# Transformer block: decayed causal attention, gated depthwise convolution, and MLP

A Trainium2 kernel in raw Bass, and a series of changes to it. Each change is traced through the code, then its result is given.

The kernel runs attention with a learned per-key decay beside a gated 31-tap convolution, mixes the two and applies an MLP to 512 tokens behind 16 meta tokens. Weights arrive as numbered chunks in four raw slots; `high` on ACT and `low` split each into two float32r parts in two slots, and PE multiplies the parts into PSUM. Heads go in pairs over steps (s, k): while PE projects pair k, it scores the eight head-and-query-block units of pair k - 1 and transposes and multiplies out each one step later, with row maxima on the Vector engine and exponentials on ACT. Convolution taps fill the Vector engine's spare time, and Pool builds constants, moves decay rows and sums the convolution. Only counting semaphores order the engines; inside hardware loops a count becomes `it * per + k`.

## The inputs

The reference program's inputs, by name, type and shape:

~~~text
x: float32 [1, 512, 1024]
meta_tokens: float32 [16, 1024]
norm_mix_gain: float32 [1, 1024]
w_in: float32 [1, 1024, 7184]
b_forget: float32 [1, 16]
w_attn_out: float32 [1, 1024, 1024]
b_glu: float32 [1, 2048]
conv_dw_w: float32 [1, 31, 1024]
conv_dw_b: float32 [1, 1024]
conv_ln_gain: float32 [1, 1024]
conv_ln_bias: float32 [1, 1024]
w_conv_out: float32 [1, 1024, 1024]
b_conv_out: float32 [1, 1024]
w_out: float32 [1, 1024, 1024]
norm_mlp_gain: float32 [1, 1024]
w_mlp_up: float32 [1, 1024, 4096]
w_mlp_down: float32 [1, 4096, 1024]
final_norm_gain: float32 [1024]
~~~

## The kernel

This version passes the check below. Parts that the changes do not touch are left out, as marked.

~~~python
from contextlib import ExitStack
import concourse.bass as bass
from concourse import mybir
F32 = mybir.dt.float32
F32R = mybir.dt.float32r
ALU = mybir.AluOpType
ACT = mybir.ActivationFunctionType
AX_X = mybir.AxisListType.X
P = 128
D = 1024
KT = D // P
NT = 512
META = 16
T = NT + META
H = 16
HD = 64
PAIRS = H // 2
QT = NT // P
TAPS = 31
HALF = T // 2
FF = 4 * D
BLOCKS = FF // D
RMS_EPS = 1e-6
LN_EPS = 1e-5
MASKED = 1.0e30
O_Q, O_K, O_V, O_F = 0, D, 2 * D, 3 * D
O_GLU = O_F + H
O_GA = O_GLU + 2 * D
O_GC = O_GA + D
PAD = TAPS - 1 - META
UW = PAD + T
TAPS_EARLY = 7
TAPS_MID = 1
TAPS_LATE = TAPS - TAPS_EARLY - TAPS_MID
TAPS_STEP = (3, 3, 3, 3, 3, 3, 2, 3)
MID_STEP = (0, 0, 2, 2, 0, 0, 2, 2)
assert sum(TAPS_STEP) == TAPS_LATE and sum(MID_STEP) == KT * TAPS_MID
SQ_POOL = 5
RAW = 4
SPLIT = 2
N_F = 0
N_GLU = 1
N_PAIR = N_GLU + 2 * KT
N_GC = N_PAIR + 4 * PAIRS
N_AO = N_GC + KT
N_CO = N_AO + KT
N_WO = N_CO + KT
N_MLP = N_WO + KT
N_ALL = N_MLP + 2 * KT * BLOCKS
R_BGV = TAPS
R_BGS = TAPS + 1
R_CB = TAPS + 2
R_LG = TAPS + 3
R_LB = TAPS + 4
R_CO = TAPS + 5
R_G2 = TAPS + 6
NR = TAPS + 7
def build(nc, x, meta_tokens, norm_mix_gain, w_in, b_forget, w_attn_out, b_glu, conv_dw_w, conv_dw_b,
# ... lines 59 to 61 left out
    with ExitStack() as ctx:
        def sb(name, shape, dt=F32):
            return ctx.enter_context(nc.sbuf_tensor(name, shape, dt))
        def sem(name):
            return ctx.enter_context(nc.semaphore(name))
# ... lines 67 to 82 left out
        pT_meta = sb("pT_meta", [META, 2, P])
        o_sb = sb("o_sb", [P, 2, QT * P])
        nmax = sb("nmax", [P, 8])
        rsum = sb("rsum", [P, 8])
        rinv = sb("rinv", [P, 8])
        ident = sb("ident", [P, P])
        mask = sb("mask", [P, T])
        ones = sb("ones", [P, 1])
        mean_w = sb("mean_w", [P, P])
        prm = sb("prm", [P, KT * NR])
        eps_rms = sb("eps_rms", [P, 1])
        eps_ln = sb("eps_ln", [P, 1])
        bf = sb("bf", [H, 1])
        ss = sb("ss", [P, QT + 1])
        sd = sb("sd", [P, QT + 1])
        rstd = sb("rstd", [P, QT + 1])
        with ExitStack() as pairs_only:
            k_a, k_b, q_a, q_b = (pairs_only.enter_context(nc.sbuf_tensor(name, [P, 2, 2, width], F32R))
# ... lines 101 to 104 left out
        decay_dram = nc.dram_tensor("decay_dram", (2, H * T), F32R, kind="Internal").ap()
        pj = ctx.enter_context(nc.psum_tensor("pj", [P, 2, 1024], F32))
        pS = ctx.enter_context(nc.psum_tensor("pS", [P, 1024], F32))
        pTO = ctx.enter_context(nc.psum_tensor("pTO", [P, 1024], F32))
# ... lines 109 to 125 left out
        dec_rows = prob[0:H, :, :].bitcast(F32R)
        def count(k, it=None, per=0):
            return k if it is None else it * per + k
        def wait(eng, signal, k, it=None, per=0):
            if it is None and k <= 0:
                return
            assert k > 0
            eng.wait_ge(signal, count(k, it, per))
        def par(row, m):
            return prm[:, ds(m * NR + row, 1)]
        def feat(buf, m):
            return buf[:, ds(m * NT, NT)]
        def feat_in(buf, m):
            return buf[:, ds(m * T, NT)]
        def conv_gate(m):
            return u[:, ds(m * UW, NT)]
        AT = 512 - HALF
        def prod(c, width=NT):
            return pj[:, c % 2, AT:AT + T] if width == T else pj[:, c % 2, 0:NT]
        HALVES = ((N_ALL - 2, 0), (N_ALL - 1, 0), (N_ALL - 2, 1), (N_ALL - 1, 1))
        HT = NT // 2
        def half_prod(c, h):
            return pj[:, c % 2, 512 * h:512 * h + HT]
        def y_psum(t):
            return (pS[:, :], pTO[:, :], pj[:, 1, :], pj[:, 0, :])[t]
        def in_cols(buf, t):
            view = buf[:, :].rearrange("p (m t) -> p m t", t=T)
            return view[:, :, 0:META] if t == QT else view[:, :, META + t * P:META + (t + 1) * P]
        ORDER = (QT,) + tuple(range(QT))
        def in_psum(t):
            if t == QT:
                return pj[:, 1, 0:KT * META].rearrange("p (m t) -> p m t", t=META)
            return (pS[:, :], pTO[:, :], pj[:, 1, :], pS[:, :])[t].rearrange("p (m t) -> p m t", t=P)
        def scores(q):
            nk = META + P * (q + 1)
            at = (0, 512, 0, AT)[q]
            return pS[:, at:at + nk]
# ... lines 163 to 175 left out
        s_g1 = sem("s_g1")
        s_again = sem("s_again")
        s_x = [sem(f"s_x{t}") for t in range(QT + 1)]
        s_par = sem("s_par")
        s_bf = sem("s_bf")
        s_const = sem("s_const")
        s_one = sem("s_one")
        s_pT = sem("s_pT")
        s_ss = sem("s_ss")
        s_sd = sem("s_sd")
        s_rstd = sem("s_rstd")
        s_xs = sem("s_xs")
        s_xT = sem("s_xT")
# ... lines 189 to 255 left out
            def load(src, c, it=None, per=4):
                if it is not None or c >= RAW:
                    wait(sp, s_hi, c - RAW + 1, it, per)
                    wait(sp, s_lo, c - RAW + 1, it, per)
                sp.dma_start(raw[:, c % RAW, :].rearrange("p (k n) -> p k n", n=P), src).then_inc(s_raw[c % RAW], 16)
            def columns(w, col, rows=None):
                src = w[0][:, ds(col, P)] if rows is None else w[0][rows, ds(col, P)]
                return src.rearrange("(k p) n -> p k n", p=P)
# ... lines 264 to 301 left out
        def _(pool):
            nc.gpsimd.memset(eps_rms[:, :], RMS_EPS).then_inc(s_const, 1)
            nc.gpsimd.memset(ident[:, :], 0.0).then_inc(s_const, 1)
            nc.gpsimd.memset(mask[:, :], 0.0).then_inc(s_const, 1)
            nc.gpsimd.memset(ones[:, :], 1.0).then_inc(s_const, 1)
            nc.gpsimd.memset(mean_w[:, :], 1.0 / D).then_inc(s_const, 1)
            nc.gpsimd.memset(eps_ln[:, :], LN_EPS).then_inc(s_const, 1)
            pool.wait_ge(s_const, 6)
            nc.gpsimd.affine_select(out=ident[:, :], in_=ident[:, :], compare_op=ALU.not_equal, fill=1.0,
                                    base=0, pattern=[[-1, P]], channel_multiplier=1).then_inc(s_const, 1)
            nc.gpsimd.affine_select(out=mask[:, T - P:T], in_=mask[:, T - P:T], compare_op=ALU.is_ge, fill=MASKED,
                                    base=0, pattern=[[-1, P]], channel_multiplier=1).then_inc(s_const, 1)
            for r0, rows, src in ((0, TAPS, conv_dw_w[0]), (R_BGV, 2, b_glu[0].rearrange("(a d) -> a d", d=D)),
                                  (R_CB, 1, conv_dw_b), (R_LG, 1, conv_ln_gain), (R_LB, 1, conv_ln_bias),
                                  (R_CO, 1, b_conv_out), (R_G2, 1, norm_mlp_gain)):
                pool.dma_start(prow[r0:r0 + rows, :], src).then_inc(s_par, 16)
            pool.dma_start(bf[:, :], b_forget.rearrange("a h -> h a")).then_inc(s_bf, 16)
            pool.wait_ge(s_f, 9)
            for part in range(2):
                pool.dma_start(decay_dram[part, :].rearrange("(h t) -> h t", t=T),
                               dec_rows[:, part, :]).then_inc(s_decw, 16)
            pool.wait_ge(s_decw, 32)
            def rows_back(pair, slot):
                pool.dma_start(k_b[HD:HD + 2, slot, :, :].rearrange("p h t -> p (h t)"),
                               decay_dram[:, ds(pair * (2 * T), 2 * T)]).then_inc(s_dec[slot], 16)
            rows_back(0, 0)
            rows_back(1, 1)
            nc.gpsimd.memset(conv_sum[:, :], 0.0).then_inc(s_csum, 1)
            def add_conv(m, it=None):
                wait(pool, s_conv, KT * (TAPS_EARLY + TAPS_MID) + TAPS_LATE * (m + 1), it, 2 * TAPS_LATE)
                wait(pool, s_csum, m + 1, it, 2)
                nc.gpsimd.tensor_tensor(conv_sum[:, :], conv_sum[:, :], feat(cv, count(m, it, 2)), ALU.add).then_inc(s_csum, 1)
            with pool.Fori(0, PAIRS // 2 - 1) as it:
                for slot in range(2):
                    pool.wait_ge(s_S, it * 16 + 8 * (slot + 1))
                    rows_back(it * 2 + (slot + 2), slot)
                    add_conv(slot, it)
            add_conv(KT - 2)
            add_conv(KT - 1)
            pool.wait_ge(s_S, 8 * PAIRS)
            nc.gpsimd.memset(sq_sum, 0.0).then_inc(s_sqsum, 1)
            for m in range(SQ_POOL):
                pool.wait_ge(s_sq, m + 1)
                pool.wait_ge(s_sqsum, m + 1)
                nc.gpsimd.tensor_tensor(sq_sum, sq_sum, prob[:, m % 2, 0:NT], ALU.add).then_inc(s_sqsum, 1)
        @block.scalar
        def _(act):
            A = nc.scalar.activation
            def high(c, it=None, per=4):
                wait(act, s_raw[c % RAW], 16 * (c // RAW + 1), it, 16 * per // RAW)
                wait(act, s_mm, c - SPLIT + 1, it, per)
                A(w_hi[:, c % SPLIT, :], raw[:, c % RAW, :], ACT.Copy).then_inc(s_hi, 1)
            act.dma_start(x_meta, meta_tokens[:, :]).then_inc(s_x[QT], 16)
            act.wait_ge(s_const, 1)
            A(sd[:, 0:1], eps_rms[:, :], ACT.Sqrt).then_inc(s_sd, 1)
            act.wait_ge(s_sd, 1)
            def token_root(i, t):
                n = P if t < QT else META
                src = x_tok[:, t, :] if t < QT else x_meta
                act.wait_ge(s_x[t], 16)
                wait(act, s_ss, i)
                A(junk[0:n, 0:D], src, ACT.Square, accum_out=ss[0:n, t:t + 1]).then_inc(s_ss, 1)
                act.wait_ge(s_ss, i + 1)
                A(sd[0:n, t:t + 1], ss[0:n, t:t + 1], ACT.Sqrt, bias=eps_rms[0:n, :], scale=1.0 / D).then_inc(s_sd, 1)
            def in_high(i, t):
                act.wait_ge(s_xT, i + 1)
                A(in_cols(in_hi, t), in_psum(t), ACT.Copy).then_inc(s_inhi, 1)
            for i, t in enumerate(ORDER):
                token_root(i, t)
                if 2 <= i <= 3:
                    in_high(i - 2, ORDER[i - 2])
                if i == 3:
                    high(0)
                    in_high(2, ORDER[2])
            for i in (3, 4):
                in_high(i, ORDER[i])
            high(1)
            act.wait_ge(s_pT, 1)
            A(prm[:, :], pTO[:, 512:512 + KT * NR], ACT.Copy).then_inc(s_sig, 1)
            act.wait_ge(s_sig, 1)
            high(2)
            act.wait_ge(s_f, 2)
            A(f_e, f_e, ACT.Abs).then_inc(s_f, 1)
            act.wait_ge(s_f, 3)
            A(f_e, f_e, ACT.Exp, scale=-1.0).then_inc(s_f, 1)
            act.wait_ge(s_f, 4)
            A(f_e, f_e, ACT.Ln, bias=ones[0:H, 0:1]).then_inc(s_f, 1)
            with act.Fori(0, KT // 2) as it:
                for j in range(2):
                    m = it * 2 + j
                    act.wait_ge(s_mm, it * 4 + (N_GLU + 2 * j + 1))
                    act.wait_ge(s_u, it * 2 + (j + 1))
                    A(vT[:, :], prod(N_GLU + 2 * j, T), ACT.Sigmoid, bias=par(R_BGS, m)).then_inc(s_sig, 1)
                    high(N_GLU + 2 * j + 2, it)
                    high(N_GLU + 2 * j + 3, it)
            act.wait_ge(s_f, 7)
            A(dec_rows[:, 0, :], f_m, ACT.Copy).then_inc(s_f, 1)
            def softmax(s, k, it=None):
                U = 8 * k + s
                wait(act, s_max, U + 1, it, 16)
                nk = META + P * (s % QT + 1)
                A(prob[:, s % 2, 0:nk], prob[:, s % 2, 0:nk], ACT.Exp, bias=nmax[:, s:s + 1], scale=-1.0,
                  accum_out=rsum[:, s:s + 1]).then_inc(s_exp, 1)
            def probs_real(s, k, it=None):
                U = 8 * k + s
                wait(act, s_T, U + 1, it, 16)
                wait(act, s_pv, U - 1, it, 16)
                nr = P * (s % QT + 1)
                A(pT_meta[:, s % 2, :], pO7[0:META, 0:P], ACT.Copy).then_inc(s_pm, 1)
                A(pT[:, s % 2, 0:nr], pT6[:, 0:nr], ACT.Copy).then_inc(s_pr, 1)
            def out_high(k, it=None):
                wait(act, s_oT, k + 1, it, 2)
                A(feat(mid_hi, count(k, it, 2)), pT6, ACT.Copy).then_inc(s_ohi, 1)
            def pair_step(s, k, it=None):
                c = N_PAIR + 4 * k + s // 2
                if s % 2 == 0 and c > N_PAIR:
                    wait(act, s_mm, c, it, 8)
                if s == 0 and k > 0:
                    A(feat(ga, count(k - 1, it, 2)), prod(c - 1), ACT.Copy).then_inc(s_gev, 1)
                if s == 2:
                    if k == 0:
                        act.wait_ge(s_u, KT + 1)
                    wait(act, s_vT, 2 * k, it, 4)
                    A(vT[:, :], prod(c - 1, T), ACT.Copy).then_inc(s_vev, 1)
                if s in (4, 6):
                    dst, width, scale, done = (q_a, NT, -HD ** -0.5, s_qh) if s == 4 else (k_a, T, 1.0, s_kh)
                    for h in range(2):
                        A(dst[0:HD, k % 2, h, :], prod(c - 1, width)[h * HD:(h + 1) * HD, :], ACT.Copy,
                          scale=scale).then_inc(done, 1)
                attention_step(s, k, it)
                if s == 4:
                    wait(act, s_qh, 2 * k + 2, it, 4)
                    A(q_b[0:HD, k % 2, :, :], q_a[0:HD, k % 2, :, :].bitcast(F32), ACT.Copy).then_inc(s_dup, 1)
                if s == 6:
                    wait(act, s_kh, 2 * k + 2, it, 4)
                    A(k_a[HD:P, k % 2, :, :], k_a[0:HD, k % 2, :, :].bitcast(F32), ACT.Copy).then_inc(s_dup, 1)
                if s % 2 == 0 and c > N_PAIR:
                    high(c + 1, it, 8)
                if s == 4:
                    wait(act, s_vT, 2 * k + 1, it, 4)
                    A(v_real[:, k % 2, :], pT6, ACT.Copy).then_inc(s_v, 1)
                if s == 5:
                    wait(act, s_vT, 2 * k + 2, it, 4)
                    A(v_meta[:, k % 2, :], pT6[0:META, 0:P], ACT.Copy).then_inc(s_v, 1)
            def attention_step(s, k, it=None):
                if s == 0 and k >= 2:
                    probs_real(7, k - 2, it)
                if s > 0 and 1 <= k <= PAIRS:
                    probs_real(s - 1, k - 1, it)
                if 1 <= k <= PAIRS:
                    softmax(s, k - 1, it)
                if s == 2 and k >= 2:
                    out_high(k - 2, it)
# ... lines 455 to 461 left out
            for k in (PAIRS, PAIRS + 1):
                for s in range(8):
                    c = N_PAIR + 4 * k + s // 2
                    if s % 2 == 0:
                        act.wait_ge(s_mm, c)
                        if c == N_GC:
                            A(feat(ga, KT - 1), prod(c - 1), ACT.Copy).then_inc(s_gev, 1)
                        else:
                            m = c - 1 - N_GC
                            act.wait_ge(s_conv, KT * (TAPS_EARLY + TAPS_MID) + TAPS_LATE * (m + 1))
                            A(conv_gate(m), prod(c - 1), ACT.Copy).then_inc(
                                s_gev if c < N_AO - 1 else s_ev, 1)
# ... lines 474 to 491 left out
            def conv_high(m):
                act.wait_ge(s_s, m + 1)
                A(feat_in(in_hi, m), feat(cv, m), ACT.Copy).then_inc(s_chi, 1)
# ... lines 495 to 513 left out
            for m in range(KT):
                high(N_WO + m + 1)
                act.wait_ge(s_rT, m + 1)
                A(feat(res, m), pT6 if m % 2 == 0 else pO7, ACT.Copy).then_inc(s_res, 1)
                act.wait_ge(s_ev, N_WO + m - N_AO + 3)
                wait(act, s_hacc, m)
                A(prob[:, m % 2, 0:NT], feat(res, m), ACT.Square).then_inc(s_hsq, 1)
                A(feat_in(in_hi, m), feat(res, m), ACT.Copy, scale=par(R_G2, m)).then_inc(s_ghi, 1)
            def mlp(k, it=None, last=False):
                for j in range(KT):
                    c = N_MLP + 2 * KT * k + j
                    if not (k == 0 and j == 1):
                        high(c + 1, it, 2 * KT)
                    if k == 0 and j == 0:
                        act.wait_ge(s_hsum, 1)
                        A(bc[:, 0, :], pS[:, 0:NT], ACT.Sqrt, bias=eps_rms[:, :]).then_inc(s_hsd, 1)
                        high(c + 2)
                    wait(act, s_relu, KT * k + j + 1, it, KT)
                    A(prob[:, j % 2, 0:NT], pT[:, j % 2, :], ACT.Square).then_inc(s_hf, 1)
                    wait(act, s_hf, KT * k + j + 1, it, KT)
                    A(feat(mid_hi, j), prob[:, j % 2, 0:NT], ACT.Copy).then_inc(s_fhi, 1)
                for j in range(KT):
                    c = N_MLP + 2 * KT * k + KT + j
# ... lines 537 to 542 left out
            for t in range(QT):
# ... lines 544 to 546 left out
                act.wait_ge(s_yss, t + 1)
                A(sd[:, t:t + 1], ss[:, t:t + 1], ACT.Sqrt, bias=eps_rms[:, :], scale=1.0 / D).then_inc(s_ysd, 1)
        @block.vector
        def _(dve):
            V = nc.vector
            def low(c, it=None, per=4):
                wait(dve, s_hi, c + 1, it, per)
                V.tensor_tensor(w_lo[:, c % SPLIT, :], raw[:, c % RAW, :], w_hi[:, c % SPLIT, :].bitcast(F32),
                                ALU.subtract).then_inc(s_lo, 1)
            V.memset(f_one, 1.0).then_inc(s_one, 1)
            V.memset(q_b[HD:HD + 2, :, :, :].bitcast(F32), -1.0).then_inc(s_one2, 1)
            dve.wait_ge(s_g1, 16)
            def scale_tokens(i, t):
                n = P if t < QT else META
                dve.wait_ge(s_sd, i + 2)
                V.reciprocal(rstd[0:n, t:t + 1], sd[0:n, t:t + 1]).then_inc(s_rstd, 1)
                dve.wait_ge(s_rstd, i + 1)
                V.scalar_tensor_tensor(out=xs_tok[:, t, :] if t < QT else xs_meta,
                                       in0=x_tok[:, t, :] if t < QT else x_meta, scalar=rstd[0:n, t:t + 1],
                                       in1=gain_in[0:n, :], op0=ALU.mult, op1=ALU.mult).then_inc(s_xs, 1)
            def in_low(i, t):
                dve.wait_ge(s_inhi, i + 1)
                V.tensor_tensor(in_cols(in_lo, t), in_psum(t), in_cols(in_hi, t).bitcast(F32),
                                ALU.subtract).then_inc(s_inlo, 1)
            for i, t in enumerate(ORDER):
                scale_tokens(i, t)
# ... lines 573 to 584 left out
            dve.wait_ge(s_bf, 16)
            V.tensor_scalar(f_e, prod(N_F, T)[0:H, :], bf[:, :], None, ALU.add).then_inc(s_f, 1)
            V.tensor_scalar(f_m, prod(N_F, T)[0:H, :], bf[:, :], 0.0, ALU.add, ALU.min).then_inc(s_f, 1)
            low(2)
            dve.wait_ge(s_f, 5)
            V.tensor_tensor(f_l, f_e, f_m, ALU.subtract).then_inc(s_f, 1)
            dve.wait_ge(s_f, 6)
            dve.wait_ge(s_one, 1)
            V.tensor_tensor_scan(f_m, f_one, f_l, 0.0, ALU.mult, ALU.add).then_inc(s_f, 1)
            def tap(j, m, done):
                dst = feat(cv, m)
                src = u[:, ds(m * UW + j, NT)]
                if j == 0:
                    V.tensor_scalar(dst, src, par(0, m), par(R_CB, m), ALU.mult, ALU.add).then_inc(s_conv, 1)
                else:
                    dve.wait_ge(s_conv, done)
                    V.scalar_tensor_tensor(out=dst, in0=src, scalar=par(j, m), in1=dst, op0=ALU.mult,
                                           op1=ALU.add).then_inc(s_conv, 1)
            with dve.Fori(0, KT // 2) as it:
                for jj in range(2):
                    m = it * 2 + jj
                    g = N_GLU + 2 * jj
                    low(g + 2, it)
                    dve.wait_ge(s_mm, it * 4 + (g + 2))
                    dve.wait_ge(s_sig, it * 2 + (jj + 2))
                    V.scalar_tensor_tensor(out=u[:, ds(m * UW + PAD, T)], in0=prod(g + 1, T), scalar=par(R_BGV, m),
                                           in1=vT[:, :], op0=ALU.add, op1=ALU.mult).then_inc(s_u, 1)
                    dve.wait_ge(s_u, it * 2 + (jj + 2))
                    for j in range(TAPS_EARLY):
                        if j == 3:
                            low(g + 3, it)
                        tap(j, m, it * (2 * TAPS_EARLY) + (jj * TAPS_EARLY + j))
            dve.wait_ge(s_f, 8)
            V.tensor_tensor(dec_rows[:, 1, :], f_m, dec_rows[:, 0, :].bitcast(F32), ALU.subtract).then_inc(s_f, 1)
            def row_max(s, k, it=None):
                U = 8 * k + s
                nk = META + P * (s % QT + 1)
                wait(dve, s_S, U + 1, it, 16)
                wait(dve, s_T, U - 1, it, 16)
                V.tensor_tensor_reduce(prob[:, s % 2, 0:nk], scores(s % QT), mask[:, T - nk:T], 1.0, 3.0e38,
                                       ALU.add, ALU.min, nmax[:, s:s + 1]).then_inc(s_max, 1)
            def sum_reciprocal(s, k, it=None):
                U = 8 * k + s
                wait(dve, s_exp, U + 1, it, 16)
                V.reciprocal(rinv[:, s:s + 1], rsum[:, s:s + 1]).then_inc(s_rinv, 1)
            def head_out(s, k, it=None):
                U = 8 * k + s
                wait(dve, s_pv, U + 1, it, 16)
                wait(dve, s_rinv, U + 1, it, 16)
                at = (s % QT) * P + (s // QT) * HD
                V.tensor_scalar(o_sb[:, k % 2, at:at + HD], pO7[:, P:P + HD], rinv[:, s:s + 1], None,
                                ALU.mult).then_inc(s_o, 1)
            def taps(s, k, it, first, last):
                for i in range(sum(TAPS_STEP[:s]) + first, sum(TAPS_STEP[:s]) + last):
                    tap(TAPS_EARLY + TAPS_MID + i, count(k - 1, it, 2),
                        count(KT * (TAPS_EARLY + TAPS_MID) + TAPS_LATE * (k - 1) + i, it, 2 * TAPS_LATE))
            def attention_step(s, k, it=None):
                if 1 <= k <= PAIRS:
                    row_max(s, k - 1, it)
                if s in (4, 6) and k < PAIRS:
                    c = N_PAIR + 4 * k + s // 2 - 1
                    hi, dst, rows, width, scale, ready, done = (
                        (q_a, q_a, slice(HD, P), NT, -HD ** -0.5, s_qh, s_ql) if s == 4 else
                        (k_a, k_b, slice(0, HD), T, 1.0, s_kh, s_kl))
                    for h in range(2):
                        wait(dve, ready, 2 * k + 2, it, 4)
                        V.scalar_tensor_tensor(out=dst[rows, k % 2, h, :], in0=prod(c, width)[h * HD:(h + 1) * HD, :],
                                               scalar=scale, in1=hi[0:HD, k % 2, h, :].bitcast(F32), op0=ALU.mult,
                                               op1=ALU.subtract).then_inc(done, 1)
                if s % 2 == 0 and k == 0 and s > 0:
                    low(N_PAIR + s // 2 + 1)
                if k == 0:
                    for i in range(sum(MID_STEP[:s]), sum(MID_STEP[:s + 1])):
                        j, m = divmod(i, KT)
                        tap(TAPS_EARLY + j, m, KT * (TAPS_EARLY + j) if j == 0 else KT * TAPS_EARLY + i - KT + 1)
                elif k <= PAIRS:
                    taps(s, k, it, 0, 1)
                before = (7, k - 2) if s == 0 else (s - 1, k - 1)
                has = k >= 2 if s == 0 else 1 <= k <= PAIRS
                if has:
                    sum_reciprocal(*before, it)
                if 1 <= k <= PAIRS:
                    taps(s, k, it, 1, TAPS_STEP[s])
                if has:
                    head_out(*before, it)
                if s == 2 and k >= 2:
                    wait(dve, s_ohi, k - 1, it, 2)
                    V.tensor_tensor(feat(mid_lo, count(k - 2, it, 2)), pT6,
                                    feat(mid_hi, count(k - 2, it, 2)).bitcast(F32), ALU.subtract).then_inc(s_olo, 1)
            def pair_step(s, k, it=None):
                c = N_PAIR + 4 * k + s // 2
                attention_step(s, k, it)
                if s % 2 == 0 and k > 0:
                    low(c + 1, it, 8)
            for k in range(2):
                for s in range(8):
                    pair_step(s, k)
            for k in range(2, PAIRS):
                for s in range(8):
                    pair_step(s, k)
            for k in (PAIRS, PAIRS + 1):
                for s in range(8):
                    if k <= PAIRS:
                        pair_step(s, k)
                        continue
                    if s % 2 == 0:
                        low(N_PAIR + 4 * k + s // 2 + 1)
                    attention_step(s, k)
                    if s == 2:
                        dve.wait_ge(s_mus, 1)
                    for m in {2: range(5), 4: range(5, KT)}.get(s, ()):
                        V.tensor_tensor(feat(cv, m), feat(cv, m), bc[:, 0, :], ALU.subtract).then_inc(s_xc, 1)
                    for m in {5: (SQ_POOL,), 6: range(SQ_POOL + 1, KT)}.get(s, ()):
                        dve.wait_ge(s_sq, m + 1)
                        dve.wait_ge(s_sqsum, m + 1)
                        V.tensor_tensor(sq_sum, sq_sum, prob[:, m % 2, 0:NT], ALU.add).then_inc(s_sqsum, 1)
            low(N_AO + 1)
            dve.wait_ge(s_lsd, 1)
            V.reciprocal(bc[:, 1, :], bc[:, 1, :]).then_inc(s_lr, 1)
            dve.wait_ge(s_lr, 1)
            def silu(m):
                dve.wait_ge(s_y, 2 * m + 2)
                V.tensor_tensor(feat(cv, m), pT[:, m % 2, :], prob[:, m % 2, 0:NT], ALU.mult).then_inc(s_s, 1)
                dve.wait_ge(s_chi, m + 1)
                V.tensor_tensor(feat_in(in_lo, m), feat(cv, m), feat_in(in_hi, m).bitcast(F32),
                                ALU.subtract).then_inc(s_clo, 1)
            for m in range(KT):
                c = N_AO + m
# ... lines 713 to 721 left out
            with dve.Fori(0, KT // 4) as it:
                for j in range(4):
# ... lines 724 to 728 left out
                    V.scalar_tensor_tensor(out=pT[:, j % 2, :], in0=prod(c), scalar=par(R_CO, m), in1=conv_gate(m),
                                           op0=ALU.add, op1=ALU.mult).then_inc(s_ev, 1)
                    dve.wait_ge(s_ev, it * 4 + (c - N_AO + 3))
                    V.tensor_tensor(feat(ga, m), pT[:, j % 2, :], feat(ga, m), ALU.add).then_inc(s_mix, 1)
                    dve.wait_ge(s_mhi, m + 1)
                    V.tensor_tensor(feat(mid_lo, m), feat(ga, m), feat(mid_hi, m).bitcast(F32),
                                    ALU.subtract).then_inc(s_mlo, 1)
            V.memset(bc[:, 1, :], 0.0).then_inc(s_hacc, 1)
            for m in range(KT):
# ... lines 738 to 740 left out
                dve.wait_ge(s_res, m + 1)
                V.tensor_tensor(feat(res, m), prod(c), feat(res, m), ALU.add).then_inc(s_ev, 1)
                dve.wait_ge(s_hsq, m + 1)
                dve.wait_ge(s_hacc, m + 1)
# ... lines 745 to 777 left out
            def add_half(i):
                c, h = HALVES[i]
                dve.wait_ge(s_half, i + 1)
                at = (c - N_ALL + KT) * NT + h * HT
                V.tensor_tensor(res[:, at:at + HT], half_prod(c, h), res[:, at:at + HT], ALU.add).then_inc(s_acc, 1)
# ... lines 783 to 794 left out
        def _(pe):
# ... lines 796 to 817 left out
            def begin(c, it=None, per=4):
                wait(pe, s_lo, c + 1, it, per)
                wait(pe, s_ev, c - N_AO + 1, it, per)
            def tokens_transpose(i, t):
                pe.wait_ge(s_xs, i + 1)
                if i >= 3:
                    pe.wait_ge(s_inlo, i - 2)
                for m in range(KT):
                    src = xs_tok[:, t, m * P:(m + 1) * P] if t < QT else xs_meta[:, m * P:(m + 1) * P]
                    n = P if t < QT else META
                    last = nc.tensor.transpose(in_psum(t)[:, m, :], src, ident[0:n, 0:n])
                last.then_inc(s_xT, 1)
            def forget_products(h, kt0, kt1):
                for i in range(3 * kt0, 3 * kt1):
                    kt, what = divmod(i, 3)
                    last = mm(prod(N_F, T)[:, h * HALF:(h + 1) * HALF],
                              (w_hi, w_hi, w_lo)[what][:, N_F % SPLIT, kt * P:(kt + 1) * P],
                              (in_hi, in_lo, in_hi)[what][:, kt * T + h * HALF:kt * T + (h + 1) * HALF],
                              start=i == 0, stop=i == 3 * KT - 1)
                return last
            pe.wait_ge(s_const, 8)
            for i in range(QT):
                tokens_transpose(i, ORDER[i])
            pe.wait_ge(s_lo, 1)
            pe.wait_ge(s_inlo, 3)
            forget_products(0, 0, KT // 2)
# ... lines 844 to 852 left out
            with pe.Fori(0, KT // 2) as it:
                for j in range(2):
                    g = N_GLU + 2 * j
                    pe.wait_ge(s_lo, it * 4 + (g + 1))
                    pe.wait_ge(s_sig, it * 2 + (j + 1))
                    chunk(g, 0, total, in_hi, in_lo, T)
                    pe.wait_ge(s_lo, it * 4 + (g + 2))
                    pe.wait_ge(s_u, it * 2 + (j + 1))
                    pe.wait_ge(s_f, 2)
                    chunk(g + 1, 0, total, in_hi, in_lo, T)
            def unit_scores(s, k, it=None):
                U = 8 * k + s
                h, q = divmod(s, QT)
                if s == 0:
                    wait(pe, s_dup, 2 * k + 2, it, 4)
                    wait(pe, s_ql, 2 * k + 2, it, 4)
                    wait(pe, s_kl, 2 * k + 2, it, 4)
                    wait(pe, s_dec[k % 2], 16 * (k // 2 + 1), it, 16)
                wait(pe, s_max, U if q in (0, 3) else U - 1, it, 16)
                dst = scores(q)
                nk = META + P * (q + 1)
                rows = HD + 2
                for a, b in (((0, nk),) if q < 3 else ((0, HALF), (HALF, nk))):
                    mm(dst[:, a:b], q_a[:, k % 2, h, q * P:(q + 1) * P], k_a[:, k % 2, h, a:b], start=True, stop=False)
                    last = mm(dst[:, a:b], q_b[0:rows, k % 2, h, q * P:(q + 1) * P], k_b[0:rows, k % 2, h, a:b],
                              start=False, stop=True)
                last.then_inc(s_S, 1)
            def unit_transpose(s, k, it=None):
                U = 8 * k + s
                wait(pe, s_exp, U + 1, it, 16)
                wait(pe, s_o, U, it, 16)
                wait(pe, s_pr, U, it, 16)
                nc.tensor.transpose(pO7[:, 0:P], prob[:, s % 2, 0:P], ident[:, :])
                for t in range(s % QT + 1):
                    last = nc.tensor.transpose(pT6[:, t * P:(t + 1) * P],
                                               prob[:, s % 2, META + t * P:META + (t + 1) * P], ident[:, :])
                last.then_inc(s_T, 1)
            def unit_out(s, k, it=None):
                U = 8 * k + s
# ... lines 892 to 902 left out
            CUTS = (0, 4, 7, total // 2)
            def pair_step(s, k, it=None):
                c = N_PAIR + 4 * k + s // 2
                width = T if k < PAIRS and s // 2 in (0, 2) else NT
                at = [total // 2 * (s % 2) + i for i in CUTS]
                if s % 2 == 0:
                    wait(pe, s_lo, c + 1, it, 8)
                    if k < PAIRS:
                        signal, n, per = ((s_kl, 2 * k, 4), (s_gev, k, 2), (s_vev, k + 1, 2), (s_ql, 2 * k + 2, 4))[s // 2]
                    elif c == N_GC:
                        signal, n, per = s_kl, 2 * PAIRS, 0
                    else:
                        signal, n, per = s_gev, c - N_GC + PAIRS - 1, 0
                    wait(pe, signal, n, it, per)
                if k == 0 and s == 2:
                    pe.wait_ge(s_u, KT + 1)
                chunk(c, at[0], at[1], in_hi, in_lo, width)
                has = k >= 2 if s == 0 else 1 <= k <= PAIRS
                before = (7, k - 2) if s == 0 else (s - 1, k - 1)
                if 1 <= k <= PAIRS:
                    unit_scores(s, k - 1, it)
                chunk(c, at[1], at[2], in_hi, in_lo, width)
                if has:
                    if s == 3 and k >= 2:
                        wait(pe, s_olo, k - 1, it, 2)
                    if k < PAIRS and s in (5, 6):
                        wait(pe, s_v, 2 * k + s - 4, it, 4)
                    unit_transpose(*before, it)
                chunk(c, at[2], at[3], in_hi, in_lo, width)
                if has:
                    unit_out(*before, it)
                if s == 2 and k >= 2:
                    pair_out(k - 2, it)
                if k < PAIRS and s == 4:
                    wait(pe, s_vev, k + 1, it, 2)
                    for t in range(QT):
                        last = nc.tensor.transpose(pT6[:, t * P:(t + 1) * P], vT[:, META + t * P:META + (t + 1) * P],
                                                   ident[:, :])
                    last.then_inc(s_vT, 1)
                if k < PAIRS and s == 5:
                    wait(pe, s_v, 2 * k + 1, it, 4)
                    nc.tensor.transpose(pT6[:, 0:P], vT[:, 0:P], ident[:, :]).then_inc(s_vT, 1)
            def pair_out(k, it=None):
                wait(pe, s_o, 8 * k + 8, it, 16)
                for q in range(QT):
                    last = nc.tensor.transpose(pT6[:, q * P:(q + 1) * P], o_sb[:, k % 2, q * P:(q + 1) * P], ident[:, :])
                last.then_inc(s_oT, 1)
            pe.wait_ge(s_sig, KT + 1)
            pe.wait_ge(s_one2, 1)
            for k in range(2):
                for s in range(8):
                    pair_step(s, k)
            with pe.Fori(0, PAIRS // 2 - 1) as it:
                for k in (2, 3):
                    for s in range(8):
# ... lines 958 to 960 left out
            for s in range(8):
                pair_step(s, PAIRS + 1)
                if s == 1:
                    pe.wait_ge(s_csum, KT + 1)
                    pe.wait_ge(s_exp, 8 * PAIRS)
                    mm(pS[:, 0:NT], mean_w[:, :], conv_sum[:, :], start=True, stop=True).then_inc(s_mu, 1)
                if s == 7:
                    pe.wait_ge(s_sqsum, KT + 1)
                    mm(pS[:, NT:2 * NT], mean_w[:, :], sq_sum, start=True, stop=True).then_inc(s_var, 1)
            for n0, hi, lo, ready in ((N_AO, mid_hi, mid_lo, s_olo), (N_CO, in_hi, in_lo, s_clo)):
                with pe.Fori(0, KT // 4) as it:
# ... lines 972 to 984 left out
            def mlp_begin(c, k, j, it, up):
                wait(pe, s_lo, c + 1, it, 2 * KT)
                if k == 0 and up and j < 2:
                    pe.wait_ge(s_ev, c - N_AO + 1)
                elif up and j < 2:
                    wait(pe, s_acc, KT * k - 1 + j, it, KT)
                elif up:
                    wait(pe, s_relu, KT * k + j - 1, it, KT)
                elif j < 2:
                    wait(pe, s_relu, KT * (k + 1) - 1 + j, it, KT)
                else:
                    wait(pe, s_acc, KT * k + j - 1, it, KT)
# ... lines 997 to 1015 left out
            def half_chunk(i):
                c, h = HALVES[i]
                wait(pe, s_lo, c + 1)
                wait(pe, s_acc, KT * (BLOCKS - 1) + (c - 2) - (N_ALL - KT) + 1)
                for n in range(3 * KT):
                    kt, what = divmod(n, 3)
                    at = kt * NT + h * HT
                    last = mm(half_prod(c, h), (w_hi, w_hi, w_lo)[what][:, c % SPLIT, kt * P:(kt + 1) * P],
                              (mid_hi, mid_lo, mid_hi)[what][:, at:at + HT], start=n == 0, stop=n == 3 * KT - 1)
                last.then_inc(s_half, 1)
            def back(t):
                for m in range(KT):
                    need = KT * (BLOCKS - 1) + m + 1 + (2 if t >= 2 and m >= KT - 2 else 0)
                    pe.wait_ge(s_acc, max(need, KT * BLOCKS + (0, 0, 1, 2)[t] if t >= 2 else 0))
                    last = nc.tensor.transpose(y_psum(t)[:, m * P:(m + 1) * P], res[:, m * NT + t * P:m * NT + (t + 1) * P],
                                               ident[:, :])
                last.then_inc(s_yT, 1)
# ... lines 1033 to 1040 left out
_INS = ["x", "meta_tokens", "norm_mix_gain", "w_in", "b_forget", "w_attn_out", "b_glu", "conv_dw_w", "conv_dw_b",
        "conv_ln_gain", "conv_ln_bias", "w_conv_out", "b_conv_out", "w_out", "norm_mlp_gain", "w_mlp_up",
        "w_mlp_down", "final_norm_gain"]
_OUTS = [((1, NT, D), "float32")]
def kernel(**inputs):
# ... lines 1046 to 1051 left out
    for name in _INS:
        a = _np.ascontiguousarray(inputs[name])
        arrays[f"in_{name}_dram"] = a
        args.append(nc.dram_tensor(f"in_{name}_dram", a.shape, _mybir.dt.from_np(a.dtype), kind="ExternalInput").ap())
    for i, (shape, dtype) in enumerate(_OUTS):
        dt = _mybir.dt.from_np(_np.dtype(dtype))
        args.append(nc.dram_tensor(f"out_{i}_dram", shape, dt, kind="ExternalOutput").ap())
# ... lines 1059 to 1063 left out
~~~

## The check

Each version is built for the chip and then run in the instruction-level simulator with its race detector on. The run must end, and the outputs must be finite and agree with the reference within bounds. A version can fail by a data race (a PSUM bank conflict among them), a semaphore race, a deadlock, NaN or inf, wrong values, a read of memory that it has not written, or a refusal by the build. The simulator fills memory that was never written with NaN and refuses most reads of bytes that still belong to an earlier tile.

## Change 1, to the kernel above

~~~diff
--- before.py
+++ after.py
@@ -679,9 +679,10 @@
             for k in range(2):
                 for s in range(8):
                     pair_step(s, k)
-            for k in range(2, PAIRS):
-                for s in range(8):
-                    pair_step(s, k)
+            with dve.Fori(0, PAIRS // 2 - 1) as it:
+                for k in (2, 3):
+                    for s in range(8):
+                        pair_step(s, k, it)
             for k in (PAIRS, PAIRS + 1):
                 for s in range(8):
                     if k <= PAIRS:
@@ -868,7 +869,7 @@
                     wait(pe, s_ql, 2 * k + 2, it, 4)
                     wait(pe, s_kl, 2 * k + 2, it, 4)
                     wait(pe, s_dec[k % 2], 16 * (k // 2 + 1), it, 16)
-                wait(pe, s_max, U if q in (0, 3) else U - 1, it, 16)
+                wait(pe, s_exp, U if q in (0, 3) else U - 1, it, 16)
                 dst = scores(q)
                 nk = META + P * (q + 1)
                 rows = HD + 2
~~~

The change turns the Vector engine's unrolled passes over k = 2 to PAIRS - 1 into a hardware loop, and makes unit_scores wait on s_exp instead of s_max before overwriting scores. Two things are to be checked: whether every count and buffer index in the looped pair_step matches its unrolled value, and whether s_exp can always reach the awaited count without work that PE issues later.

`dve.Fori(0, PAIRS // 2 - 1)` makes three trips over k = 2 and 3, so the true pair is 2·it + k, from 2 to 7. Each pair adds 8 to s_S, s_T, s_exp, s_pv and s_rinv, and their waits pass per 16. s_qh and s_kh gain 2 and use 4, s_ohi gains 1 and uses 2, s_conv gains TAPS_LATE and uses `2 * TAPS_LATE`, `low` advances four chunks and uses 8. `k % 2`, `c % SPLIT` and `c % RAW` repeat because a trip moves k by 2 and c by 8. The smallest awaited count, k - 1 on s_ohi, is 1. Every looped value equals its unrolled one.

In PE's step s, unit U waits for s_exp U in the tightest case. Softmax of unit U - 1 stands in ACT's step s - 1 and waits for s_max U. That row_max needs s_S U and s_T U - 2, and probs_real before the softmax needs s_T U - 1; PE issued all of these by step s - 1. The s_mm counts ahead name chunks, and the s_vT and s_oT counts ahead name transposes, that PE issued by step s - 2. Nothing needs step s, and because softmax awaits s_max, the scores have been read.

Verdict: it passes the check.

Result: the version passed the check.

## Change 2, on top of change 1

~~~diff
--- before.py
+++ after.py
@@ -22,7 +22,7 @@
 BLOCKS = FF // D
 RMS_EPS = 1e-6
 LN_EPS = 1e-5
-MASKED = 1.0e30
+MASKED = -1.0e30
 O_Q, O_K, O_V, O_F = 0, D, 2 * D, 3 * D
 O_GLU = O_F + H
 O_GA = O_GLU + 2 * D
@@ -86,8 +86,10 @@
         rsum = sb("rsum", [P, 8])
         rinv = sb("rinv", [P, 8])
         ident = sb("ident", [P, P])
-        mask = sb("mask", [P, T])
-        ones = sb("ones", [P, 1])
+        ident_r = sb("ident_r", [P, P], F32R)
+        mask = sb("mask", [P, P])
+        mask_r = sb("mask_r", [P, P], F32R)
+        ones = sb("ones", [P, P])
         mean_w = sb("mean_w", [P, P])
         prm = sb("prm", [P, KT * NR])
         eps_rms = sb("eps_rms", [P, 1])
@@ -179,6 +181,7 @@
         s_par = sem("s_par")
         s_bf = sem("s_bf")
         s_const = sem("s_const")
+        s_constr = sem("s_constr")
         s_one = sem("s_one")
         s_pT = sem("s_pT")
         s_ss = sem("s_ss")
@@ -309,7 +312,7 @@
             pool.wait_ge(s_const, 6)
             nc.gpsimd.affine_select(out=ident[:, :], in_=ident[:, :], compare_op=ALU.not_equal, fill=1.0,
                                     base=0, pattern=[[-1, P]], channel_multiplier=1).then_inc(s_const, 1)
-            nc.gpsimd.affine_select(out=mask[:, T - P:T], in_=mask[:, T - P:T], compare_op=ALU.is_ge, fill=MASKED,
+            nc.gpsimd.affine_select(out=mask[:, :], in_=mask[:, :], compare_op=ALU.is_ge, fill=MASKED,
                                     base=0, pattern=[[-1, P]], channel_multiplier=1).then_inc(s_const, 1)
             for r0, rows, src in ((0, TAPS, conv_dw_w[0]), (R_BGV, 2, b_glu[0].rearrange("(a d) -> a d", d=D)),
                                   (R_CB, 1, conv_dw_b), (R_LG, 1, conv_ln_gain), (R_LB, 1, conv_ln_bias),
@@ -376,6 +379,9 @@
             for i in (3, 4):
                 in_high(i, ORDER[i])
             high(1)
+            act.wait_ge(s_const, 8)
+            A(ident_r[:, :], ident[:, :], ACT.Copy).then_inc(s_constr, 1)
+            A(mask_r[:, :], mask[:, :], ACT.Copy).then_inc(s_constr, 1)
             act.wait_ge(s_pT, 1)
             A(prm[:, :], pTO[:, 512:512 + KT * NR], ACT.Copy).then_inc(s_sig, 1)
             act.wait_ge(s_sig, 1)
@@ -399,8 +405,9 @@
             def softmax(s, k, it=None):
                 U = 8 * k + s
                 wait(act, s_max, U + 1, it, 16)
+                wait(act, s_T, U - 1, it, 16)
                 nk = META + P * (s % QT + 1)
-                A(prob[:, s % 2, 0:nk], prob[:, s % 2, 0:nk], ACT.Exp, bias=nmax[:, s:s + 1], scale=-1.0,
+                A(prob[:, s % 2, 0:nk], scores(s % QT), ACT.Exp, bias=nmax[:, s:s + 1],
                   accum_out=rsum[:, s:s + 1]).then_inc(s_exp, 1)
             def probs_real(s, k, it=None):
                 U = 8 * k + s
@@ -554,7 +561,7 @@
                 V.tensor_tensor(w_lo[:, c % SPLIT, :], raw[:, c % RAW, :], w_hi[:, c % SPLIT, :].bitcast(F32),
                                 ALU.subtract).then_inc(s_lo, 1)
             V.memset(f_one, 1.0).then_inc(s_one, 1)
-            V.memset(q_b[HD:HD + 2, :, :, :].bitcast(F32), -1.0).then_inc(s_one2, 1)
+            V.memset(q_b[HD:HD + 2, :, :, :].bitcast(F32), 1.0).then_inc(s_one2, 1)
             dve.wait_ge(s_g1, 16)
             def scale_tokens(i, t):
                 n = P if t < QT else META
@@ -618,11 +625,8 @@
             V.tensor_tensor(dec_rows[:, 1, :], f_m, dec_rows[:, 0, :].bitcast(F32), ALU.subtract).then_inc(s_f, 1)
             def row_max(s, k, it=None):
                 U = 8 * k + s
-                nk = META + P * (s % QT + 1)
                 wait(dve, s_S, U + 1, it, 16)
-                wait(dve, s_T, U - 1, it, 16)
-                V.tensor_tensor_reduce(prob[:, s % 2, 0:nk], scores(s % QT), mask[:, T - nk:T], 1.0, 3.0e38,
-                                       ALU.add, ALU.min, nmax[:, s:s + 1]).then_inc(s_max, 1)
+                V.tensor_reduce(nmax[:, s:s + 1], scores(s % QT), AX_X, ALU.max, negate=True).then_inc(s_max, 1)
             def sum_reciprocal(s, k, it=None):
                 U = 8 * k + s
                 wait(dve, s_exp, U + 1, it, 16)
@@ -644,7 +648,7 @@
                 if s in (4, 6) and k < PAIRS:
                     c = N_PAIR + 4 * k + s // 2 - 1
                     hi, dst, rows, width, scale, ready, done = (
-                        (q_a, q_a, slice(HD, P), NT, -HD ** -0.5, s_qh, s_ql) if s == 4 else
+                        (q_a, q_a, slice(HD, P), NT, HD ** -0.5, s_qh, s_ql) if s == 4 else
                         (k_a, k_b, slice(0, HD), T, 1.0, s_kh, s_kl))
                     for h in range(2):
                         wait(dve, ready, 2 * k + 2, it, 4)
@@ -874,9 +878,12 @@
                 nk = META + P * (q + 1)
                 rows = HD + 2
                 for a, b in (((0, nk),) if q < 3 else ((0, HALF), (HALF, nk))):
+                    diagonal = b == nk
                     mm(dst[:, a:b], q_a[:, k % 2, h, q * P:(q + 1) * P], k_a[:, k % 2, h, a:b], start=True, stop=False)
                     last = mm(dst[:, a:b], q_b[0:rows, k % 2, h, q * P:(q + 1) * P], k_b[0:rows, k % 2, h, a:b],
-                              start=False, stop=True)
+                              start=False, stop=not diagonal)
+                    if diagonal:
+                        last = mm(dst[:, nk - P:nk], ident_r[:, :], mask_r[:, :], start=False, stop=True)
                 last.then_inc(s_S, 1)
             def unit_transpose(s, k, it=None):
                 U = 8 * k + s
@@ -949,6 +956,7 @@
                     last = nc.tensor.transpose(pT6[:, q * P:(q + 1) * P], o_sb[:, k % 2, q * P:(q + 1) * P], ident[:, :])
                 last.then_inc(s_oT, 1)
             pe.wait_ge(s_sig, KT + 1)
+            pe.wait_ge(s_constr, 2)
             pe.wait_ge(s_one2, 1)
             for k in range(2):
                 for s in range(8):
~~~

The change flips the scores' sign convention, adds the causal mask by a matmul of ident_r and mask_r, and has softmax read scores from pS directly. Two things are to be checked: whether the query parts written to q_a and q_b keep scores within bounds under the new sign, and whether each pS region stays untouched until both row_max and softmax have read it.

ACT still writes rows 0:HD of q_a with `-HD ** -0.5`, giving -q/8. The Vector engine writes rows HD:P as q/8 minus that, which is q/4. k_a holds the high key in both halves, so the first matmul gives +q/8 times it. q_b copies -q/8, so only its product with k_b has the wrong sign, and k_b's key rows hold the rounding residue of k. The error stays at rounding size, within the bounds. Decay rows meet 1.0, masked columns get -1.0e30, and Exp adds the negated maximum.

Scores for q = 0 and 2 lie in bank 0 of pS, q = 1 in bank 1, and q = 3 (columns 248 to 776) in both. The mask matmul adds onto columns its piece has just written, at 400 ≥ HALF for q = 3. softmax follows row_max through s_max, and unit_scores waits for s_exp. For q = 0 and 3 the previous user is unit U - 1, covered by count U; for q = 1 and 2 it is U - 2, covered by U - 1. softmax's s_T U - 1 guards the prob slot.

Verdict: it passes the check.

Result: the version passed the check.

## Change 3, on top of change 2

~~~diff
--- before.py
+++ after.py
@@ -29,11 +29,11 @@
 O_GC = O_GA + D
 PAD = TAPS - 1 - META
 UW = PAD + T
-TAPS_EARLY = 7
-TAPS_MID = 1
+TAPS_EARLY = 12
+TAPS_MID = 3
 TAPS_LATE = TAPS - TAPS_EARLY - TAPS_MID
-TAPS_STEP = (3, 3, 3, 3, 3, 3, 2, 3)
-MID_STEP = (0, 0, 2, 2, 0, 0, 2, 2)
+TAPS_STEP = (2, 2, 2, 2, 2, 2, 2, 2)
+MID_STEP = (3, 3, 3, 3, 3, 3, 3, 3)
 assert sum(TAPS_STEP) == TAPS_LATE and sum(MID_STEP) == KT * TAPS_MID
 SQ_POOL = 5
 RAW = 4
@@ -319,6 +319,14 @@
                                   (R_CO, 1, b_conv_out), (R_G2, 1, norm_mlp_gain)):
                 pool.dma_start(prow[r0:r0 + rows, :], src).then_inc(s_par, 16)
             pool.dma_start(bf[:, :], b_forget.rearrange("a h -> h a")).then_inc(s_bf, 16)
+            def low(c, it=None, per=4):
+                wait(pool, s_hi, c + 1, it, per)
+                nc.gpsimd.tensor_tensor(w_lo[:, c % SPLIT, :], raw[:, c % RAW, :], w_hi[:, c % SPLIT, :].bitcast(F32),
+                                        ALU.subtract).then_inc(s_lo, 1)
+            pool.wait_ge(s_lo, N_GLU + 2)
+            with pool.Fori(0, KT // 2) as it:
+                for j in range(4):
+                    low(N_GLU + 2 + j, it)
             pool.wait_ge(s_f, 9)
             for part in range(2):
                 pool.dma_start(decay_dram[part, :].rearrange("(h t) -> h t", t=T),
@@ -327,6 +335,8 @@
             def rows_back(pair, slot):
                 pool.dma_start(k_b[HD:HD + 2, slot, :, :].rearrange("p h t -> p (h t)"),
                                decay_dram[:, ds(pair * (2 * T), 2 * T)]).then_inc(s_dec[slot], 16)
+            for j in range(2, 4):
+                low(N_PAIR + j)
             rows_back(0, 0)
             rows_back(1, 1)
             nc.gpsimd.memset(conv_sum[:, :], 0.0).then_inc(s_csum, 1)
@@ -336,11 +346,16 @@
                 nc.gpsimd.tensor_tensor(conv_sum[:, :], conv_sum[:, :], feat(cv, count(m, it, 2)), ALU.add).then_inc(s_csum, 1)
             with pool.Fori(0, PAIRS // 2 - 1) as it:
                 for slot in range(2):
+                    for j in range(4):
+                        low(N_PAIR + 4 * (slot + 1) + j, it, 8)
                     pool.wait_ge(s_S, it * 16 + 8 * (slot + 1))
                     rows_back(it * 2 + (slot + 2), slot)
                     add_conv(slot, it)
-            add_conv(KT - 2)
-            add_conv(KT - 1)
+            for m in (KT - 2, KT - 1):
+                for j in range(4):
+                    low(N_PAIR + 4 * (m + 1) + j)
+                add_conv(m)
+            low(N_AO - 4)
             pool.wait_ge(s_S, 8 * PAIRS)
             nc.gpsimd.memset(sq_sum, 0.0).then_inc(s_sqsum, 1)
             for m in range(SQ_POOL):
@@ -431,7 +446,7 @@
                     wait(act, s_vT, 2 * k, it, 4)
                     A(vT[:, :], prod(c - 1, T), ACT.Copy).then_inc(s_vev, 1)
                 if s in (4, 6):
-                    dst, width, scale, done = (q_a, NT, -HD ** -0.5, s_qh) if s == 4 else (k_a, T, 1.0, s_kh)
+                    dst, width, scale, done = (q_a, NT, HD ** -0.5, s_qh) if s == 4 else (k_a, T, 1.0, s_kh)
                     for h in range(2):
                         A(dst[0:HD, k % 2, h, :], prod(c - 1, width)[h * HD:(h + 1) * HD, :], ACT.Copy,
                           scale=scale).then_inc(done, 1)
@@ -611,15 +626,12 @@
                 for jj in range(2):
                     m = it * 2 + jj
                     g = N_GLU + 2 * jj
-                    low(g + 2, it)
                     dve.wait_ge(s_mm, it * 4 + (g + 2))
                     dve.wait_ge(s_sig, it * 2 + (jj + 2))
                     V.scalar_tensor_tensor(out=u[:, ds(m * UW + PAD, T)], in0=prod(g + 1, T), scalar=par(R_BGV, m),
                                            in1=vT[:, :], op0=ALU.add, op1=ALU.mult).then_inc(s_u, 1)
                     dve.wait_ge(s_u, it * 2 + (jj + 2))
                     for j in range(TAPS_EARLY):
-                        if j == 3:
-                            low(g + 3, it)
                         tap(j, m, it * (2 * TAPS_EARLY) + (jj * TAPS_EARLY + j))
             dve.wait_ge(s_f, 8)
             V.tensor_tensor(dec_rows[:, 1, :], f_m, dec_rows[:, 0, :].bitcast(F32), ALU.subtract).then_inc(s_f, 1)
@@ -655,12 +667,10 @@
                         V.scalar_tensor_tensor(out=dst[rows, k % 2, h, :], in0=prod(c, width)[h * HD:(h + 1) * HD, :],
                                                scalar=scale, in1=hi[0:HD, k % 2, h, :].bitcast(F32), op0=ALU.mult,
                                                op1=ALU.subtract).then_inc(done, 1)
-                if s % 2 == 0 and k == 0 and s > 0:
-                    low(N_PAIR + s // 2 + 1)
                 if k == 0:
                     for i in range(sum(MID_STEP[:s]), sum(MID_STEP[:s + 1])):
                         j, m = divmod(i, KT)
-                        tap(TAPS_EARLY + j, m, KT * (TAPS_EARLY + j) if j == 0 else KT * TAPS_EARLY + i - KT + 1)
+                        tap(TAPS_EARLY + j, m, KT * TAPS_EARLY if j == 0 else KT * TAPS_EARLY + i - KT + 1)
                 elif k <= PAIRS:
                     taps(s, k, it, 0, 1)
                 before = (7, k - 2) if s == 0 else (s - 1, k - 1)
@@ -678,8 +688,6 @@
             def pair_step(s, k, it=None):
                 c = N_PAIR + 4 * k + s // 2
                 attention_step(s, k, it)
-                if s % 2 == 0 and k > 0:
-                    low(c + 1, it, 8)
             for k in range(2):
                 for s in range(8):
                     pair_step(s, k)
@@ -693,6 +701,7 @@
                         pair_step(s, k)
                         continue
                     if s % 2 == 0:
+                        dve.wait_ge(s_lo, N_AO - 3)
                         low(N_PAIR + 4 * k + s // 2 + 1)
                     attention_step(s, k)
                     if s == 2:
~~~

The change moves the low calls of chunks 3 to 53 from the Vector engine to Pool, redistributes the convolution taps, and makes ACT's scale for q_a positive. Two things are to be checked: whether s_lo counts chunks in order across the handover from Pool to the Vector engine, through low(N_AO + 1), and whether Pool's queue of low, rows_back and add_conv never waits on work that needs its later entries.

Pool starts behind `pool.wait_ge(s_lo, N_GLU + 2)`, three increments, supplied by chunks 0 to 2. Its calls then run 3 to 18, 19 and 20, 21 to 44, 45 to 52, and `low(N_AO - 4)` = 53, which is 51 calls. `dve.wait_ge(s_lo, N_AO - 3)` asks for 54 = 3 + 51, so every Pool call has landed before the Vector engine's low(54). Chunks 54 to 57 follow at s = 0, 2, 4, 6, and low(58) after them on that queue. Slot 1's previous writer for chunk 55 is chunk 53, inside the 54.

Chunks 3 to 18 need ACT's gate loop, which uses no decay rows. Chunks 19 and 20 need ACT's k = 0 steps, where no scores exist. For pair m, Pool's four calls 17 + 4(m + 1) onward are exactly what PE needs in k = m + 1, where s_S reaches 8(m + 1). add_conv(m) waits for s_conv 120 + 16(m + 1), taps that the Vector engine issues in that same k without an s_lo wait. rows_back(m + 2) is first awaited in k = m + 3. low(53) asks for s_hi 54, below the 55 that the Vector engine's low(54) asks for where it stood before. No wait needs a later Pool entry.

Verdict: it passes the check.

Result: the version passed the check.

## Change 4, on top of change 2

~~~diff
--- before.py
+++ after.py
@@ -29,11 +29,11 @@
 O_GC = O_GA + D
 PAD = TAPS - 1 - META
 UW = PAD + T
-TAPS_EARLY = 7
-TAPS_MID = 1
+TAPS_EARLY = 12
+TAPS_MID = 3
 TAPS_LATE = TAPS - TAPS_EARLY - TAPS_MID
-TAPS_STEP = (3, 3, 3, 3, 3, 3, 2, 3)
-MID_STEP = (0, 0, 2, 2, 0, 0, 2, 2)
+TAPS_STEP = (2, 2, 2, 2, 2, 2, 2, 2)
+MID_STEP = (3, 3, 3, 3, 3, 3, 3, 3)
 assert sum(TAPS_STEP) == TAPS_LATE and sum(MID_STEP) == KT * TAPS_MID
 SQ_POOL = 5
 RAW = 4
@@ -319,6 +319,14 @@
                                   (R_CO, 1, b_conv_out), (R_G2, 1, norm_mlp_gain)):
                 pool.dma_start(prow[r0:r0 + rows, :], src).then_inc(s_par, 16)
             pool.dma_start(bf[:, :], b_forget.rearrange("a h -> h a")).then_inc(s_bf, 16)
+            def low(c, it=None, per=4):
+                wait(pool, s_hi, c + 1, it, per)
+                nc.gpsimd.tensor_tensor(w_lo[:, c % SPLIT, :], raw[:, c % RAW, :], w_hi[:, c % SPLIT, :].bitcast(F32),
+                                        ALU.subtract).then_inc(s_lo, 1)
+            pool.wait_ge(s_lo, N_GLU + 2)
+            with pool.Fori(0, KT // 2) as it:
+                for j in range(4):
+                    low(N_GLU + 2 + j, it)
             pool.wait_ge(s_f, 9)
             for part in range(2):
                 pool.dma_start(decay_dram[part, :].rearrange("(h t) -> h t", t=T),
@@ -327,6 +335,8 @@
             def rows_back(pair, slot):
                 pool.dma_start(k_b[HD:HD + 2, slot, :, :].rearrange("p h t -> p (h t)"),
                                decay_dram[:, ds(pair * (2 * T), 2 * T)]).then_inc(s_dec[slot], 16)
+            for j in range(2, 4):
+                low(N_PAIR + j)
             rows_back(0, 0)
             rows_back(1, 1)
             nc.gpsimd.memset(conv_sum[:, :], 0.0).then_inc(s_csum, 1)
@@ -336,11 +346,16 @@
                 nc.gpsimd.tensor_tensor(conv_sum[:, :], conv_sum[:, :], feat(cv, count(m, it, 2)), ALU.add).then_inc(s_csum, 1)
             with pool.Fori(0, PAIRS // 2 - 1) as it:
                 for slot in range(2):
+                    for j in range(4):
+                        low(N_PAIR + 4 * (slot + 1) + j, it, 8)
                     pool.wait_ge(s_S, it * 16 + 8 * (slot + 1))
                     rows_back(it * 2 + (slot + 2), slot)
                     add_conv(slot, it)
-            add_conv(KT - 2)
-            add_conv(KT - 1)
+            for m in (KT - 2, KT - 1):
+                for j in range(4):
+                    low(N_PAIR + 4 * (m + 1) + j)
+                add_conv(m)
+            low(N_AO - 4)
             pool.wait_ge(s_S, 8 * PAIRS)
             nc.gpsimd.memset(sq_sum, 0.0).then_inc(s_sqsum, 1)
             for m in range(SQ_POOL):
@@ -431,7 +446,7 @@
                     wait(act, s_vT, 2 * k, it, 4)
                     A(vT[:, :], prod(c - 1, T), ACT.Copy).then_inc(s_vev, 1)
                 if s in (4, 6):
-                    dst, width, scale, done = (q_a, NT, -HD ** -0.5, s_qh) if s == 4 else (k_a, T, 1.0, s_kh)
+                    dst, width, scale, done = (q_a, NT, HD ** -0.5, s_qh) if s == 4 else (k_a, T, 1.0, s_kh)
                     for h in range(2):
                         A(dst[0:HD, k % 2, h, :], prod(c - 1, width)[h * HD:(h + 1) * HD, :], ACT.Copy,
                           scale=scale).then_inc(done, 1)
@@ -611,15 +626,12 @@
                 for jj in range(2):
                     m = it * 2 + jj
                     g = N_GLU + 2 * jj
-                    low(g + 2, it)
                     dve.wait_ge(s_mm, it * 4 + (g + 2))
                     dve.wait_ge(s_sig, it * 2 + (jj + 2))
                     V.scalar_tensor_tensor(out=u[:, ds(m * UW + PAD, T)], in0=prod(g + 1, T), scalar=par(R_BGV, m),
                                            in1=vT[:, :], op0=ALU.add, op1=ALU.mult).then_inc(s_u, 1)
                     dve.wait_ge(s_u, it * 2 + (jj + 2))
                     for j in range(TAPS_EARLY):
-                        if j == 3:
-                            low(g + 3, it)
                         tap(j, m, it * (2 * TAPS_EARLY) + (jj * TAPS_EARLY + j))
             dve.wait_ge(s_f, 8)
             V.tensor_tensor(dec_rows[:, 1, :], f_m, dec_rows[:, 0, :].bitcast(F32), ALU.subtract).then_inc(s_f, 1)
@@ -655,12 +667,10 @@
                         V.scalar_tensor_tensor(out=dst[rows, k % 2, h, :], in0=prod(c, width)[h * HD:(h + 1) * HD, :],
                                                scalar=scale, in1=hi[0:HD, k % 2, h, :].bitcast(F32), op0=ALU.mult,
                                                op1=ALU.subtract).then_inc(done, 1)
-                if s % 2 == 0 and k == 0 and s > 0:
-                    low(N_PAIR + s // 2 + 1)
                 if k == 0:
                     for i in range(sum(MID_STEP[:s]), sum(MID_STEP[:s + 1])):
                         j, m = divmod(i, KT)
-                        tap(TAPS_EARLY + j, m, KT * (TAPS_EARLY + j) if j == 0 else KT * TAPS_EARLY + i - KT + 1)
+                        tap(TAPS_EARLY + j, m, KT * TAPS_EARLY if j == 0 else KT * TAPS_EARLY + i - KT + 1)
                 elif k <= PAIRS:
                     taps(s, k, it, 0, 1)
                 before = (7, k - 2) if s == 0 else (s - 1, k - 1)
@@ -678,8 +688,6 @@
             def pair_step(s, k, it=None):
                 c = N_PAIR + 4 * k + s // 2
                 attention_step(s, k, it)
-                if s % 2 == 0 and k > 0:
-                    low(c + 1, it, 8)
             for k in range(2):
                 for s in range(8):
                     pair_step(s, k)
@@ -693,6 +701,7 @@
                         pair_step(s, k)
                         continue
                     if s % 2 == 0:
+                        dve.wait_ge(s_lo, N_AO - 3)
                         low(N_PAIR + 4 * k + s // 2 + 1)
                     attention_step(s, k)
                     if s == 2:
@@ -703,6 +712,7 @@
                         dve.wait_ge(s_sq, m + 1)
                         dve.wait_ge(s_sqsum, m + 1)
                         V.tensor_tensor(sq_sum, sq_sum, prob[:, m % 2, 0:NT], ALU.add).then_inc(s_sqsum, 1)
+            dve.wait_ge(s_lo, N_AO + 1)
             low(N_AO + 1)
             dve.wait_ge(s_lsd, 1)
             V.reciprocal(bc[:, 1, :], bc[:, 1, :]).then_inc(s_lr, 1)
~~~

The change moves the low calls of chunks 3 to 53 to Pool, redistributes the taps, makes ACT's scale for q_a positive, and adds a Vector-engine wait on s_lo before low(N_AO + 1). Two things are to be checked: whether Pool's waits in low, rows_back and add_conv can all be met in queue order, and whether the Vector engine's s_lo waits order its low calls after Pool's and can be reached.

Pool's low(c) waits for s_hi c + 1, and ACT's high(c) waits for chunk c - 2 on PE. Chunks 3 to 18 come from the gate loop, before the s_f 9 wait; 19 and 20 from k = 0, before any scores. In pass m, calls 17 + 4(m + 1) to 20 + 4(m + 1) let PE run all of k = m + 1, so s_S reaches 8(m + 1). The Vector engine has no s_lo wait there, so its 16 taps bring s_conv to 120 + 16(m + 1) for add_conv(m). rows_back(m + 2) is needed only in k = m + 3. Each wait is met in queue order.

The first Vector-engine wait asks for 54: three early chunks plus Pool's 3 to 53. low(53) stands behind add_conv(7), whose s_conv 248 is completed by taps issued before k = 9, and it asks s_hi 54 where low(54) asks 55. The four steps then issue low(54) to low(57). `dve.wait_ge(s_lo, N_AO + 1)` asks for 58 = 54 + 4, the 54 already awaited and the four issued ahead of it on the same queue, so it is reached, and low(58) follows every earlier write.

Verdict: it passes the check.

Result: the version passed the check.

## Change 5, on top of change 2

~~~diff
--- before.py
+++ after.py
@@ -22,7 +22,7 @@
 BLOCKS = FF // D
 RMS_EPS = 1e-6
 LN_EPS = 1e-5
-MASKED = -1.0e30
+MASKED = 1.0e30
 O_Q, O_K, O_V, O_F = 0, D, 2 * D, 3 * D
 O_GLU = O_F + H
 O_GA = O_GLU + 2 * D
@@ -431,7 +431,7 @@
                     wait(act, s_vT, 2 * k, it, 4)
                     A(vT[:, :], prod(c - 1, T), ACT.Copy).then_inc(s_vev, 1)
                 if s in (4, 6):
-                    dst, width, scale, done = (q_a, NT, -HD ** -0.5, s_qh) if s == 4 else (k_a, T, 1.0, s_kh)
+                    dst, width, scale, done = (q_a, NT, HD ** -0.5, s_qh) if s == 4 else (k_a, T, 1.0, s_kh)
                     for h in range(2):
                         A(dst[0:HD, k % 2, h, :], prod(c - 1, width)[h * HD:(h + 1) * HD, :], ACT.Copy,
                           scale=scale).then_inc(done, 1)
~~~

The change sets MASKED to positive 1.0e30 and makes ACT's scale for the high half of q_a positive. Two things are to be checked: whether the high and low query parts in q_a and q_b share one sign and sum to the scaled query, and whether entries that mask_r marks get weight zero from row_max's negated maximum and softmax's Exp.

ACT now writes rows 0:HD of q_a as q/8 rounded, and the Vector engine writes rows HD:P as q/8 minus that copy. Both use `HD ** -0.5`, and q_b copies the positive high part. The parts sum to the scaled query, so this place holds.

`affine_select` keeps zero where row minus column is at least 0 and fills MASKED elsewhere, so mask_r marks keys later than the query. The matmul of ident_r and mask_r adds that fill to `dst[:, nk - P:nk]`, now +1.0e30. In row p of a block, for p below 127, the maximum lies among the marked entries. A score is far below the spacing of float32 at 1.0e30, so all marked entries are equal there, and row_max stores about -1.0e30 in nmax. Exp with `bias=nmax[:, s:s + 1]` gives 1 for every marked entry and 0 for every permitted one, and rsum becomes 127 - p. The query averages the values of later tokens in its block and ignores its own past. Only row 127 escapes. The output is finite, but its values are wrong.

Verdict: it gives wrong values.

Result: the version gave wrong values.

~~~text
output 0 (1, 512, 1024): relative error 3.172e-01 (under 2e-2 is asked for); farthest at (0, 382, 267): 3.6700329780578613 for 18.390764236450195
~~~
